# A change to a kernel

A Trainium2 kernel in Tile for eight cores. Each change is traced through the code before it is run; then its result is given, and at the end why.

## The inputs

From the reference program:

~~~python
D_MODEL = 2048
BATCH = 1
SEQ = 256
DEPTH = 1
GRID_W = 64
CTX_LEN = 256
D_FF = 5632
N_MOD = 9
RET_HEADS = 8
RET_DK = 64
RET_DV = 128
RET_CHUNK = 128
RET_ROPE_BASE = 10000.0
MLA_HEADS = 8
MLA_Q_RANK = 512
MLA_KV_RANK = 256
MLA_NOPE = 128
MLA_ROPE = 64
MLA_V = 128
AXIAL_BASE = 10000.0
Q_BLOCK = 128
RMS_EPS = 1e-6
GN_EPS = 1e-5
MIX_OUT = RET_HEADS * RET_DV + MLA_HEADS * MLA_V
SPLITS = (RET_HEADS * RET_DK, RET_HEADS * RET_DK, RET_HEADS * RET_DV, RET_HEADS * RET_DV,
          MLA_Q_RANK, MLA_KV_RANK, MLA_ROPE)
MIX_IN = sum(SPLITS)
kernel_name = "hymba_retention_mla_macaron_dit"
_drawn_inputs = setup_float32
def setup_float32(seed: int = 0) -> dict:
    key = jax.random.key(0)
    ks = jax.random.split(key, 24)
    f32 = jnp.float32
    def nrm(k, shape, scale):
        return jax.random.normal(k, shape, f32) * scale
    gam = 1.0 - 2.0 ** (-5.0 - jnp.arange(RET_HEADS, dtype=f32))
    decay_logit = jnp.log(gam) - jnp.log1p(-gam)
    return {
        "x": nrm(ks[0], (BATCH, SEQ, D_MODEL), 1.0),
        "c": nrm(ks[1], (BATCH, D_MODEL), 1.0),
        "ctx": nrm(ks[2], (BATCH, CTX_LEN, D_MODEL), 1.0),
        "c_ctx": nrm(ks[3], (D_MODEL,), 1.0),
        "ada_w": nrm(ks[4], (DEPTH, D_MODEL, N_MOD * D_MODEL), 0.5 * D_MODEL ** -0.5),
        "ada_b": nrm(ks[5], (DEPTH, N_MOD * D_MODEL), 0.02),
        "norm1_g": 1.0 + nrm(ks[6], (DEPTH, D_MODEL), 0.02),
        "ffn1_w_in": nrm(ks[7], (DEPTH, D_MODEL, 2 * D_FF), D_MODEL ** -0.5),
        "ffn1_w_out": nrm(ks[8], (DEPTH, D_FF, D_MODEL), D_FF ** -0.5),
        "norm2_g": 1.0 + nrm(ks[9], (DEPTH, D_MODEL), 0.02),
        "mix_w_in": nrm(ks[10], (DEPTH, D_MODEL, MIX_IN), D_MODEL ** -0.5),
        "ret_decay_fwd": decay_logit[None, :] + nrm(ks[11], (DEPTH, RET_HEADS), 0.05),
        "ret_decay_bwd": decay_logit[None, :] + nrm(ks[12], (DEPTH, RET_HEADS), 0.05),
        "mla_q_norm_g": 1.0 + nrm(ks[13], (DEPTH, MLA_Q_RANK), 0.02),
        "mla_w_uq": nrm(ks[14], (DEPTH, MLA_Q_RANK, MLA_HEADS * (MLA_NOPE + MLA_ROPE)), MLA_Q_RANK ** -0.5),
        "mla_kv_norm_g": 1.0 + nrm(ks[15], (DEPTH, MLA_KV_RANK), 0.02),
        "mla_w_ukv": nrm(ks[16], (DEPTH, MLA_KV_RANK, MLA_HEADS * (MLA_NOPE + MLA_V)), MLA_KV_RANK ** -0.5),
        "mix_w_out": nrm(ks[17], (DEPTH, MIX_OUT, D_MODEL), MIX_OUT ** -0.5),
        "norm3_g": 1.0 + nrm(ks[18], (DEPTH, D_MODEL), 0.02),
        "ffn2_w_in": nrm(ks[19], (DEPTH, D_MODEL, 2 * D_FF), D_MODEL ** -0.5),
        "ffn2_w_out": nrm(ks[20], (DEPTH, D_FF, D_MODEL), D_FF ** -0.5),
        "final_norm_g": 1.0 + nrm(ks[21], (D_MODEL,), 0.02),
    }
def setup_float32(seed=0):
    import zlib
    import numpy as np
    out = dict(_drawn_inputs(seed))
    spreads = {}
    factors = {'ada_b': 2.892,
     'norm1_g': 8.0,
     'norm2_g': 8.0,
     'mla_q_norm_g': 8.0,
     'mla_w_uq': 2.944,
     'mla_kv_norm_g': 8.0,
     'norm3_g': 23.654,
     'final_norm_g': 7.788}
    for name, (base, spread) in spreads.items():
        noise = np.random.default_rng([zlib.crc32(name.encode()), seed]).standard_normal(out[name].shape)
        drawn = base * np.exp(spread * noise) if base else spread * noise
        out[name] = __import__('jax').numpy.asarray(drawn.astype(out[name].dtype))
    for name, factor in factors.items():
        out[name] = (out[name] * factor).astype(out[name].dtype)
    return out
def setup_inputs():
    return {k: jnp.asarray(v).astype(jnp.bfloat16) for k, v in setup_float32(0).items()}
~~~

## The kernel

This version passes the check below. Parts that the changes do not touch are left out, as marked.

~~~python
import math
import numpy as np
from concourse import mybir
import concourse.bass as bass
BF = mybir.dt.bfloat16
HF = mybir.dt.float16
F32 = mybir.dt.float32
F32R = mybir.dt.float32r
AF = mybir.ActivationFunctionType
OP = mybir.AluOpType
AX = mybir.AxisListType
ALL8 = ("core_a", "core_b", "hbm")
RG = [list(range(8))]
P = 128
D = 2048
FS = 704
EPS = 1e-6
GN_EPS = 1e-5
DEPTH = 4.4
MLA_SCALE = 192.0 ** -0.5
def input_shard_spec():
    return {
# ... lines 23 to 38 left out
C_COSR, C_SINR, C_TABQ, C_TABKC, C_TABKS = 0, 512, 1024, 1280, 1536
C_ROT, C_E, C_ER = 1792, 1856, 2112
C_END = 2368
# ... lines 42 to 71 left out
def kernel(tc, ins, outs):
    nc = tc.nc
    out = outs[0]
    sy, ve, sc_, gp, te = nc.sync, nc.vector, nc.scalar, nc.gpsimd, nc.tensor
    ET = mybir.EngineType
    import contextlib
    es = contextlib.ExitStack()
    with es:
# ... lines 80 to 82 left out
        def st(shape, dt, name, tag=None, bufs=None):
            kw = {}
            if tag:
                kw["tag"] = tag
            if bufs:
                kw["bufs"] = bufs
            return pool.tile(shape, dt, name=name, **kw)
        def bank(name, dt=F32, n=512):
            return pp.tile([P, n], dt, name=name, tag="b", bufs=8)
        mm_last = [None]
        def mm(o, l, r, start, stop):
            mm_last[0] = te.matmul(o, l, r, start=start, stop=stop, skip_group_check=True)
        dep_info = mybir.DependencyInfo(mybir.DependencyClass.Sync, mybir.DependencyReason.DATA)
        def gate(inst, dep):
            tc.add_manual_dep(inst.ins, dep.ins.name, dep_info, reason="queue order")
            return inst
        queued = []
        def ld(dst, src, cost, dep=None):
            d = sy.dma_start(out=dst, in_=src)
            total = (queued[-1][1] if queued else 0.0) + cost
            old = [q for q in queued if q[1] <= total - DEPTH]
            if old:
                gate(d, old[-1][0])
            if dep is not None:
                gate(d, dep)
            queued.append((d, total))
            return d
        cvec = st([P, 2, 16], BF, "cvec")
        sc_.dma_start(out=cvec[:, 0, :], in_=ins["c"][0].rearrange("(p k) -> p k", p=P))
        sc_.dma_start(out=cvec[:, 1, :], in_=ins["c_ctx"].rearrange("(p k) -> p k", p=P))
        xin = st([P, 4, 256], BF, "xin")
        sc_.dma_start(out=xin[:, 0:2, :], in_=ins["x"][0].rearrange("(t p) d -> p t d", p=P))
# ... lines 115 to 118 left out
        sc_.dma_start(out=rows[18:20, :], in_=ins["norm1_g"][0].rearrange("(h p) -> h p", p=P))
# ... lines 120 to 122 left out
        def load_ada(j, dep=None):
            tiles = []
            for hk in range(2):
                t = st([P, 8, 256], BF, f"ada{j}_{hk}", tag="ada", bufs=4)
                ld(t[:], aw[:, 8 * hk:8 * hk + 8, bass.ds(pid * 256 + D * j, 256)], 1.59, None if hk else dep)
                tiles.append(t)
            return tiles
        def load_ada_half(t, j, hk, dep=None):
            ld(t[:, 8 * hk:8 * hk + 8], aw[:, 8 * hk:8 * hk + 8, bass.ds(pid * 256 + D * j, 256)], 1.59, dep)
            return t[:, 8 * hk:8 * hk + 8]
        def load_win(wt, name, ks, dep=None):
            w = ins[name][0].rearrange("(k p) (g c) -> p k g c", p=P, g=2)
            for n, k in enumerate(ks):
                ld(wt[:, k], w[:, k, :, bass.ds(pid * FS, FS)], 1.09, dep if n == 0 else None)
        def load_wout(name, dep):
            wo = st([P, 8, 5, 256], BF, name + "_t", tag="wout")
            wh = st([P, 4, 256], BF, name + "_h", tag="wouth")
            w = ins[name][0].rearrange("(r f) c -> r f c", f=FS)
            for r in range(8):
                ld(wo[:, r], w[r, 0:640].rearrange("(i p) c -> p i c", p=P), 0.99, None if r else dep)
            w2 = ins[name][0].rearrange("(q e f) c -> e f q c", e=2, f=FS)
            for e in range(2):
                ld(wh[64 * e:64 * e + 64], w2[e, 640:704], 0.4)
            return wo, wh
        ada = {1: load_ada(1)}
# ... lines 148 to 150 left out
        ident = st([P, P], BF, "ident")
# ... lines 152 to 172 left out
        def bcast(cc, sem, dst, src, pat="R p f -> S p R f"):
            return cc.remote_dma_broadcast_einops(dst, src, remote_sem=sem, repeat=pat)
        def send_a2a(cc, sem, dst, src):
            inc = cc.remote_dma_broadcast_einops(dst, src, remote_sem=sem, rearrange="R p S f -> S p R f")
            cc.wait_inc(sem, inc, acquire=[dst])
        def send(cc, sem, dst, src, pat="R p f -> S p R f"):
            inc = bcast(cc, sem, dst, src, pat)
            cc.wait_inc(sem, inc, acquire=[dst])
        def rsqrt(dst, src, n):
            gp.tensor_tensor(dst, src, mhalf[:, 0:n], OP.pow)
        def rsqrt_sum(rcv, n, name):
            tot = st([P, n], F32, name + "t", tag="rst", bufs=3)
            r = st([P, n], F32R, name, tag="rs", bufs=6)
            ve.tensor_reduce(tot[:], rcv.rearrange("p r n -> p n r"), AX.X, OP.add)
            rsqrt(r[:], tot[:], n)
            return r
        def row_bcast(cols_, name):
            b = bank(name)
            for i in range(cols_.shape[1]):
                mm(b[:, 128 * i:128 * i + 128], cols_[:, i:i + 1].broadcast_to([P, P]), identr[:], i == 0, True)
            return b
        def warm(n, name):
            b = bank("warm" + name)
            for i in range(n):
                mm(b[:, 0:256], ident[:], xT[:, 0, 0:256], i == 0, i == n - 1)
# ... lines 198 to 210 left out
        if True:
# ... lines 212 to 221 left out
            def x_T(seg):
                for t in range(2 * seg, 2 * seg + 2):
                    for j in range(2):
                        te.transpose(px[:, 512 * j + 128 * t:512 * j + 128 * t + 128], xin[:, t, 128 * j:128 * j + 128], ident[:])
                ve.tensor_copy(xT[:, :, 256 * seg:256 * seg + 256],
                               px[:].rearrange("p (j f) -> p j f", j=2)[:, :, 256 * seg:256 * seg + 256])
# ... lines 228 to 233 left out
            ve.tensor_scalar(colp[:], cols[:, 0:18], 1.0, None, OP.add)
            def gemv(j, now=True, hs=(0, 1), g=None):
                g = g or bank(f"g{j}")
                for h in hs:
                    for k in range(16):
                        mm(g[:, 2 * h:2 * h + 2], ada[j][k // 8][:, k % 8, 128 * h:128 * h + 128], scc[:, k, :],
                           h == 0 and k == 0, k == 15)
                if now:
                    gemv_out(j, g)
                return g
            def gemv_out(j, g):
                for h in range(2):
                    c = 9 * h + j
                    src = g[h][:, 0:2] if isinstance(g, list) else g[:, 2 * h:2 * h + 2]
                    dst = mod[:, j, h, :]
                    if j in (1, 4, 7):
                        gcol = 18 + 2 * (j // 3) + h
                        ve.tensor_scalar(dst, src, colp[:, c:c + 1], cols[:, gcol:gcol + 1], OP.add, OP.mult)
                    elif j in (2, 8):
                        ve.tensor_scalar(dst, src, cols[:, c:c + 1], 32.0 if j == 2 else 0.5, OP.add, OP.mult)
                    else:
                        ve.tensor_scalar(dst, src, cols[:, c:c + 1], None, OP.add)
# ... lines 256 to 260 left out
            def scale_x(seg):
                for j in range(2):
                    ve.scalar_tensor_tensor(tmps[seg][:, j, :], xT[:, j, 256 * seg:256 * seg + 256],
                                            mod[:, 1, j, seg:seg + 1], rbx[seg][:, 0:256], OP.mult, OP.mult)
# ... lines 265 to 281 left out
            KS = [0, 2, 4, 6, 8, 10, 12, 14, 1, 3, 5, 7, 9, 11, 13, 15]
# ... lines 283 to 290 left out
            def ctx_in():
                rbx.append(row_bcast(rxc[:], "rbx1"))
                scale_x(1)
                sc_.activation(hss[1][:, 0, :], tmps[1][:, 0, :], AF.Identity, bias=mod[:, 0, 0, 1:2])
                ve.tensor_scalar(hss[1][:, 1, :], tmps[1][:, 1, :], mod[:, 0, 1, 1:2], None, OP.add)
# ... lines 296 to 320 left out
            def preload(func):
                sc_.activation(dum[:, 0:1], mhalf[:, 0:1], func)
# ... lines 323 to 352 left out
                def evac(i, b):
                    sg = st([P, 256], F32, f"sg{nm}{i}", tag="sg", bufs=2)
                    if i < 5:
                        sc_.activation(sg[:], b[:, 0:256], AF.Silu)
                        ve.scalar_tensor_tensor(a[:, i, :], b[:, 256:512], ascale, sg[:], OP.mult, OP.mult)
                    else:
                        sc_.activation(sg[64:128, :], b[0:64, 0:256], AF.Silu)
                        for e in range(2):
                            ve.scalar_tensor_tensor(a[64 * e:64 * e + 64, 5, :], b[64:128, 0:256], ascale, sg[64:128, :], OP.mult, OP.mult)
                def pair(i, b, k, first, last):
                    rhs = h[:, k // 2, (k % 2) * 256:(k % 2) * 256 + 256]
                    if i < 5:
                        mm(b[:, 0:256], wt[:, k, 0, 128 * i:128 * i + 128], rhs, first, last)
                        mm(b[:, 256:512], wt[:, k, 1, 128 * i:128 * i + 128], rhs, False, last)
                    else:
                        mm(b[0:64, 0:256], wt[:, k, 0, 640:704], rhs, first, last)
                        mm(b[64:128, 0:256], wt[:, k, 1, 640:704], rhs, first, last)
# ... lines 370 to 391 left out
            def late_cols():
                cps2 = bank("cps2", BF, 1024)
                te.transpose(cps2[:, 0:32], rows2[:], ident[0:32, 0:32])
                ve.tensor_copy(cols[:, 20:28], cps2[:, 0:8])
                ve.tensor_copy(fng[:], cols[:, 24:26])
# ... lines 397 to 403 left out
            def load_mw(pieces, dep=None):
                for i, (lo, n, off) in enumerate(pieces):
                    for kh in range(2):
                        ld(mw[:, 8 * kh:8 * kh + 8, lo:lo + n], mwd[:, 8 * kh:8 * kh + 8, bass.ds(off, n)], n * 0.0114)
            load_mw(mwp)
        rr = {}
# ... lines 410 to 412 left out
                def mms(i, Ss, first, last):
                    for S in Ss:
                        if i < 5:
                            lhs, rhs = wout1[:, i, 256 * S + 128 * j:256 * S + 128 * j + 128], a[:, i, :]
                        else:
                            c0, e = 256 * (S % 4) + 128 * j, 64 * (S // 4)
                            lhs, rhs = wouth1[e:e + 64, c0:c0 + 128], a[e:e + 64, 5, :]
                        ob, oc = (bs[S // 2], 256 * (S % 2)) if S < 7 else (bs[4], 0)
                        mm(ob[:, oc:oc + 256], lhs, rhs, first and (S % 2 == 0 or S == 7), last)
                def out_copy(eng, q, n=512):
                    s0 = 2 * q if q < 4 else 7
                    return eng(ps[:, j, s0:s0 + n // 256, :].rearrange("p s f -> p (s f)"), bs[q][:, 0:n])
# ... lines 425 to 443 left out
        def x1_from(seg, src, j):
            ve.scalar_tensor_tensor(x1T[seg][:, j, :], src, mod[:, 2, j, seg:seg + 1],
                                    xT[:, j, 256 * seg:256 * seg + 256], OP.mult, OP.add)
        class Norm:
            def __init__(self, xt, seg, jsc, jsh, nm, hdt=HF, down=1.0):
                self.down = down
                self.xt, self.seg, self.jsc, self.jsh, self.nm, self.hdt = xt, seg, jsc, jsh, nm, hdt
                self.sq = st([P, 2, 256], BF, "sq" + nm, tag="sq", bufs=2)
            def square(self, j):
                self.last = sc_.activation(self.sq[:, j, :], self.xt[:, j, :], AF.Square, scale=D ** -0.5 * self.down)
            def sums(self, cc, sem, ssr):
                b = bank("ssp" + self.nm)
                for t in range(2):
                    for j in range(2):
                        mm(b[:, t:t + 1], self.sq[:, j, 128 * t:128 * t + 128], ones[:, 0:1], t == 0 and j == 0, j == 1)
                s = st([P, 2], F32, "ss" + self.nm, tag="ss", bufs=2)
                self.slast = ve.tensor_scalar(s[:], b[:, 0:2], EPS / 8 * self.down ** 2, None, OP.add)
                send(cc, sem, ssr[:], s[:])
                self.ssr = ssr
            def rstd(self):
                self.r = rsqrt_sum(self.ssr[:], 2, "r" + self.nm)
            def apply(self, cc, sem, dst):
                nm = self.nm
                rb = row_bcast(self.r[:], "rb" + nm)
                hs = st([P, 2, 256], self.hdt, "hs" + nm, tag="hs", bufs=2)
                for j in range(2):
                    tmp = st([P, 256], F32, f"ht{nm}{j}", tag="ht", bufs=2)
                    ve.scalar_tensor_tensor(tmp[:], self.xt[:, j, :], mod[:, self.jsc, j, self.seg:self.seg + 1],
                                            rb[:, 0:256], OP.mult, OP.mult)
                    last = sc_.activation(hs[:, j, :], tmp[:], AF.Identity, bias=mod[:, self.jsh, j, self.seg:self.seg + 1])
                send(cc, sem, dst[:], hs[:].rearrange("p j f -> p (j f)"))
                self.hlast = last
# ... lines 476 to 480 left out
        DOWN = 1.0 / 16.0
        ncx = Norm(x1T[1], 1, 4, 3, "c2", down=DOWN)
        ffn_out(ccA, ccA.sems[4:6], a_l, psl, rcl, "l", lambda j: j and gemv(2))
        def x1_sum(seg, rc, j, norm):
            t1a = st([P, 4, 256], HF, f"tr4{seg}{j}", tag="t1")
            ve.tensor_tensor(t1a[:], rc[:, j, 0:4], rc[:, j, 4:8], OP.add)
            t2a = st([P, 2, 256], HF, f"tr2{seg}{j}", tag="t2")
            ve.tensor_tensor(t2a[:], t1a[:, 0:2], t1a[:, 2:4], OP.add)
            t3a = st([P, 256], F32, f"tr1{seg}{j}", tag="ht", bufs=2)
            ve.tensor_tensor(t3a[:], t2a[:, 0], t2a[:, 1], OP.add)
            x1_from(seg, t3a[:], j)
            norm.square(j)
# ... lines 493 to 506 left out
        with tc.collective(replica_groups=RG, sems=14,
# ... lines 508 to 510 left out
            def ctx_half(j):
                x1_sum(1, rcc, j, ncx)
                return ve.tensor_scalar(zc[:, j, 0:256], x1T[1][:, j, :], mod[:, 4, j, 1:2], None, OP.mult)
            def ctx_send(j):
                send(cc, sm[(3, 13)[j]], h2c[:, j], zc[:, j, :])
            def mid_ctx():
                nl.sums(cc, sm[11], ssl)
                nl.rstd()
                gemv(3)
                gemv(4)
                ve.tensor_scalar(mod[:, 4, :, 1], mod[:, 4, :, 1], DOWN, None, OP.mult)
                for j in range(2):
                    ve.tensor_copy(zc[:, j, 256:257], mod[:, 3, j, 1:2])
            ctab = st([P, C_END], HF, "ctab_s")
            ld(ctab[:], nc.inline_tensor(_const_table(), name="ctab")[:, :], 1.8)
# ... lines 526 to 537 left out
            def sct(shape, nm):
                n = int(np.prod(shape[1:]))
                if spos[1] + n > 4096:
                    spos[0], spos[1] = spos[0] + 1, 0
                if scr[spos[0]] is None:
                    scr[spos[0]] = st([P, 4096], HF, f"scr{spos[0]}", tag=stags[spos[0]])
                v = scr[spos[0]][0:shape[0], spos[1]:spos[1] + n]
                spos[1] += n
                return v if len(shape) == 2 else v.rearrange("p (a f) -> p a f", a=shape[1])
            pB, pA = bank("pB"), bank("pA")
            qk = sct([64, 512], "qk")
            cks = sct([64, 256], "cks")
            cqs = sct([64, 256], "cqs")
            vret = sct([P, 4, 128], "vret")
            rgs = sct([P, 2, 128], "rgs")
            qkr = sct([64, 512], "qkr")
            ckp = sct([P, 2, 512], "ckp")
            qn = sct([P, 256], "qn")
            qro = sct([P, 256], "qro")
            knT = sct([P, 512], "knT")
            kr = sct([P, 512], "kr")
            vm = sct([P, 4, 128], "vm")
            qkc = sct([64, 256], "qkc")
            ckc = sct([P, 256], "ckc")[64:128]
            yb = sct([P, 2, 128], "yb")
            ms = sct([P, 256], "ms")
            mr = sct([P, 256], "mr")
# ... lines 565 to 567 left out
            for k in range(16):
                mm(pB[:, 0:256], mw[:, k, 128:256], hk(h2l, k), k == 0, k == 15)
            sc_.activation(cks[:], pB[64:128, 0:256], AF.Copy, scale=cols[64:128, 27:28])
            send(cc, sm[4], rkl, cks[:])
            ve.tensor_copy(qk[:, 256:512], pB[0:64, 0:256])
            sc_.activation(sqB[64:96, :], pB[64:96, 0:256], AF.Square, scale=256 ** -0.5)
            for k in range(16):
                mm(pA[:, 0:256], mw[:, k, 0:128], hk(h2l, k), k == 0, k == 15)
            sc_.activation(cqs[:], pA[64:128, 0:256], AF.Copy, scale=cols[64:128, 26:27])
            send(cc, sm[5], rcq, cqs[:])
            ve.tensor_copy(qk[:, 0:256], pA[0:64, 0:256])
            sc_.activation(sqA[64:128, :], pA[64:128, 0:256], AF.Square, scale=512 ** -0.5)
            load_win(win2, "ffn2_w_in", KS[0:8])
            def lat_mid(j):
                if j:
                    return
                ada[6] = load_ada(6, rr["ev"])
                load_win(win2, "ffn2_w_in", KS[8:9])
                pcs = bank("pcs")
                for tt in range(2):
                    mm(pcs[:, tt:tt + 1], sqA[64:128, 128 * tt:128 * tt + 128], ones[64:128, 0:1], tt == 0, True)
                for tt in range(2):
                    mm(pcs[:, 2 + tt:3 + tt], sqB[64:128, 128 * tt:128 * tt + 128], ones[64:128, 0:1], False, True)
                pcv = st([P, 4], F32, "pcv")
                ve.tensor_scalar(pcv[:], pcs[:, 0:4], EPS / 8, None, OP.add)
                send(cc, sm[6], pcl[:], pcv[:])
                prot = rr["prot"] = bank("prot")
                mm(prot[0:64, :], ctab[0:64, C_ROT:C_ROT + 64], qk[:], True, True)
            def mid_c(j):
                if j:
                    ctx_half(0)
                    rr["ql"] = rsqrt_sum(pcl[:], 4, "rql")
            ffn_out(cc, sm[0:2], a_c, psc, rcc, "c", lat_mid, mid_c)
            ctx_send(0)
            rkvl = rr["ql"][:, 2:4]
            ve.tensor_copy(lat[64:128, 0:2048].rearrange("p (r f) -> p r f", r=8)[:, 0:8:2, :], rcq[:, 1:8:2, :])
            for a in range(4):
                (sc_.copy if a % 2 else ve.tensor_copy)(ckp[32 * a:32 * a + 32, :, 0:256], rkl[0:32, a:8:4, :])
            def proj_v(t, pv, ks):
                for k in ks:
                    mm(pv[:, 0:256], h2l[:, k // 2, (k % 2) * 256 + 128 * t:(k % 2) * 256 + 128 * t + 128],
                       mw[:, k, 256:512], k == 0, k == 15)
            def evac_v(t, pv):
                ve.tensor_copy(vret[:, t, :], pv[:, 0:128])
                sc_.activation(rgs[:, t, :], pv[:, 128:256], AF.Silu)
            pv0, pv1 = bank("pv0"), bank("pv1")
            proj_v(0, pv0, range(16))
            rbq = row_bcast(rr["ql"][:], "rbq")
            sc_.activation(rbs[:, 0:256], rbq[:, 0:256], AF.Copy, scale=MLA_SCALE)
            load_win(win2, "ffn2_w_in", KS[9:10], sc_.copy(rbs[:, 256:512], rbq[:, 256:512]))
            ctx_half(1)
            ctx_send(1)
            tabr = st([P, 256], F32, "tabr", tag="t2")
            ve.tensor_tensor(tabr[:], ctab[:, C_TABQ:C_TABQ + 256], rbs[:, 0:256], OP.mult)
            evac_v(0, pv0)
            pq = bank("pq")
            for m in range(2):
                for k in range(4):
                    mm(pq[:, 256 * m:256 * m + 256], wuq[:, k, 128 * m:128 * m + 128],
                       lat[:, 512 * k:512 * k + 256], m == 0 and k == 0, k == 3)
            pk = bank("pk")
            for k in range(2):
                mm(pk[:, 0:256], wukv[:, k, 0:128], ckp[:, k, 0:256], k == 0, k == 1)
            proj_v(1, pv1, range(16))
            ncx.sums(cc, sm[2], ssc)
            load_win(win2, "ffn2_w_in", KS[10:12], ncx.slast)
            ada7 = st([P, 16, 256], BF, "ada7", tag="hl")
            ada[7] = [load_ada_half(ada7, 7, 0)]
            ve.tensor_tensor(knT[:, 0:256], pk[:, 0:256], rbs[:, 256:512], OP.mult)
            ve.tensor_tensor(qn[:], pq[:, 0:256], rbs[:, 0:256], OP.mult)
            ve.tensor_tensor(qro[:], pq[:, 256:512], tabr[:], OP.mult)
            evac_v(1, pv1)
            preload(AF.Exp)
            ncx.rstd()
            r1 = st([64, 512], F32, "r1", tag="t1")
            r2 = st([64, 512], F32, "r2", tag="t2")
            ve.tensor_tensor(r1[:], qk[:], ctab[0:64, C_COSR:C_COSR + 512], OP.mult)
            ve.tensor_tensor(r2[:], rr["prot"][0:64, :], ctab[0:64, C_SINR:C_SINR + 512], OP.mult)
            pBc = bank("pBc")
            def proj_c(ks):
                for k in ks:
                    mm(pBc[:, 0:257], mw[:, k, 128:256], h2c[:, k % 2, k // 2, :], k == 0, k == 15)
            proj_c(KS[0:8])
            pe1, pe2 = bank("pe1"), bank("pe2")
            for hh in range(2):
                mm(pe1[:, 0:256], ctab[32:64, C_E + 128 * hh:C_E + 128 * hh + 128], rkl[32:64, hh, :], hh == 0, hh == 1)
            for hh in range(2):
                mm(pe2[:, 0:256], ctab[32:64, C_ER + 128 * hh:C_ER + 128 * hh + 128], rkl[32:64, hh, :], hh == 0, hh == 1)
            k1 = st([P, 256], F32, "k1", tag="ht", bufs=2)
            k2 = st([P, 256], F32, "k2", tag="ht", bufs=2)
            proj_c(KS[8:16])
            rbc2 = row_bcast(ncx.r[:], "rbc2")
            prg = bank("prg")
            for t in range(2):
                mm(prg[:, 128 * t:128 * t + 128], rgs[:, t, :], ident[:], t == 0, True)
            rgT = st([P, 256], HF, "rgT")
            rs_ = [bank("rs0"), bank("rs1")]
            def ret_scores(half):
                for e in range(2):
                    lhs = qkr[:, 256 + 128 * e:384 + 128 * e] if half == 0 else qkc[:, 128 * e:128 * e + 128]
                    mm(rs_[half][:, 256 * e:256 * e + 256], lhs, qkr[:, 0:256], e == 0, True)
            def ret_decay(half):
                ve.tensor_tensor(sd[:, 2 * half:2 * half + 2, :].rearrange("p a f -> p (a f)"), rs_[half][:],
                                 dec[:, 2 * half:2 * half + 2, :].rearrange("p a f -> p (a f)"), OP.mult)
            R2 = st([P, 256], F32, "R2", tag="sg", bufs=2)
            sc_.copy(R2[:], rbc2[:, 0:256])
            sc_.copy(k1[:], pe1[:, 0:256])
            sc_.copy(k2[:], pe2[:, 0:256])
            gp.tensor_tensor(k1[:], k1[:], ctab[:, C_TABKC:C_TABKC + 256], OP.mult)
            shc = st([P, 3], F32, "shc")
            ve.tensor_copy(shc[:, 0:1], pBc[:, 256:257])
            ve.tensor_scalar(shc[:, 1:2], pBc[:, 256:257], cols[:, 27:28], None, OP.mult)
            ve.tensor_scalar(shc[:, 2:3], pBc[:, 256:257], 256 ** -0.5, None, OP.mult)
            pvc = [bank("pvc0"), bank("pvc1")]
# ... lines 682 to 684 left out
            shs = st([P, 1], F32R, "shs")
            tB = st([P, 256], F32, "tB", tag="sg", bufs=2)
            ve.tensor_tensor(tB[:], pBc[:, 0:256], R2[:], OP.mult)
            ve.tensor_copy(shs[:], pvs[:, 0:1])
            sc_.activation(ckc, tB[64:128, :], AF.Identity, scale=cols[64:128, 27:28], bias=shc[64:128, 1:2])
            send(cc, sm[7], rkc, ckc)
            gp.tensor_tensor(k2[:], k2[:], ctab[:, C_TABKS:C_TABKS + 256], OP.mult)
            sqc_last = sc_.activation(sqC[64:96, :], tB[64:96, :], AF.Square, scale=256 ** -0.5, bias=shc[64:96, 2:3])
            ve.tensor_scalar(qkc[:], tB[0:64, :], shc[0:64, 0:1], None, OP.add)
            ve.tensor_tensor(qkr[:], r1[:], r2[:], OP.add)
            shr = st([P, 128], F32, "shr", tag="sg", bufs=2)
            def ctx_v(t, ks=range(16)):
                for k in ks:
                    mm(pvc[t][:, 0:128], h2c[:, k % 2, k // 2, 128 * t:128 * t + 128], mw[:, k, 256:384], k == 0, k == 15)
            def ctx_v_out(t):
                ve.scalar_tensor_tensor(vret[:, 2 + t, :], pvc[t][:, 0:128], ncx.r[:, t:t + 1], shr[:], OP.mult, OP.add)
            ctx_v(0)
            ret_scores(0)
            pcs2 = bank("pcs2")
            for tt in range(2):
                mm(pcs2[:, tt:tt + 1], sqC[64:128, 128 * tt:128 * tt + 128], ones[64:128, 0:1], tt == 0, True)
            pcv2 = st([P, 2], F32, "pcv2")
            pc_last = ve.tensor_scalar(pcv2[:], pcs2[:, 0:2], EPS / 8, None, OP.add)
            send(cc, sm[8], pcc[:], pcv2[:])
            gp.tensor_tensor(kr[:, 0:256], k1[:], k2[:], OP.add)
            ret_decay(0)
            pvr = row_bcast(shs[:], "pvr")
            sc_.copy(shr[:], pvr[:, 0:128])
            ctx_v_out(0)
            for a, e in enumerate((ve.tensor_copy, ve.tensor_copy, ve.tensor_copy, sc_.copy)):
                e(ckp[32 * a:32 * a + 32, :, 256:512], rkc[0:32, a:8:4, :])
            rkvc = rsqrt_sum(pcc[:], 2, "rkvc")
            ret_scores(1)
            ret_decay(1)
            ctx_v(1)
            ctx_v_out(1)
            ada[7].append(load_ada_half(ada7, 7, 1, pc_last))
            wo = st([P, 16, 256], BF, "wo", tag="rcc")
            for kh in range(2):
                ld(wo[:, 8 * kh:8 * kh + 8], ins["mix_w_out"][0].rearrange("(k p) c -> p k c", p=P)[:, 8 * kh:8 * kh + 8], 1.6,
                   None)
            ada8 = st([P, 16, 256], BF, "ada8", tag="rcl")
            ada[8] = [load_ada_half(ada8, 8, 0)]
            g5 = gemv(5, False, (0,))
            pe3 = bank("pe3")
            for k in range(2):
                mm(pk[:, 256:512], wukv[:, k, 0:128], ckp[:, k, 256:512], False, k == 1)
            for hh in range(2):
                mm(pe3[:, 0:256], ctab[96:128, C_E + 128 * hh:C_E + 128 * hh + 128], lat[96:128, 2048 + 256 * hh:2304 + 256 * hh], hh == 0, hh == 1)
            py = bank("py")
            mv = st([P, 2, 2], F32, "mv")
            for t in range(2):
                for j in range(4):
                    mm(py[:, 128 * t:128 * t + 128], sd[:, j, 128 * t:128 * t + 128], vret[:, j, :], t == 0 and j == 0, j == 3)
            rbc = row_bcast(rkvc[:], "rbc")
            sc_.copy(rgT[:], prg[:, 0:256])
            sc_.copy(kr[:, 256:512], pe3[:, 0:256])
            rbcs = st([P, 256], F32, "rbcs", tag="t1")
            sc_.copy(rbcs[:], rbc[:, 0:256])
            gr = st([P, 2], F32, "gr")
            gv = st([P, 2], F32, "gv")
            nmg = st([P, 2], F32, "nmg")
            bsts = [st([P, 6], F32, f"bst{t}", tag="bst", bufs=2) for t in range(2)]
            for t in range(2):
                ve.bn_stats(bsts[t][:], py[:, 128 * t:128 * t + 128])
            for t in range(2):
                ve.bn_aggr(mv[:, t, :], bsts[t][:])
            ve.tensor_scalar(gv[:], mv[:, :, 1], GN_EPS, None, OP.add)
            nmean = st([P, 2], F32, "nmean")
            ve.tensor_scalar(nmean[:], mv[:, :, 0], -1.0, None, OP.mult)
            rsqrt(gr[:], gv[:], 2)
            gp.tensor_tensor(nmg[:], nmean[:], gr[:], OP.mult)
            ve.tensor_tensor(knT[:, 256:512], pk[:, 256:512], rbcs[:], OP.mult)
            pvm = bank("pvm")
            for t in range(4):
                for k in range(2):
                    mm(pvm[:, 128 * t:128 * t + 128], ckp[:, k, 128 * t:128 * t + 128], wukv[:, k, 128:256],
                       t == 0 and k == 0, k == 1)
            def vm_out(t):
                rv_ = rkvl[:, t:t + 1] if t < 2 else rkvc[:, t - 2:t - 1]
                sc_.activation(vm[:, t, :], pvm[:, 128 * t:128 * t + 128], AF.Copy, scale=rv_.bitcast(F32))
            for t in range(4):
                vm_out(t)
            for t in range(2):
                sc_.activation(yb[:, t, :], py[:, 128 * t:128 * t + 128], AF.Identity, scale=gr[:, t:t + 1], bias=nmg[:, t:t + 1])
            pos_ = [bank("psc0"), bank("psc1")]
            for t in range(2):
                mm(pos_[t][:], qro[:, 128 * t:128 * t + 128], kr[:], True, False)
            for t in range(2):
                mm(pos_[t][:], qn[:, 128 * t:128 * t + 128], knT[:], False, True)
            g6 = gemv(6, False)
            pyt = bank("pyt")
            for t in range(2):
                mm(pyt[:, 128 * t:128 * t + 128], yb[:, t, :], ident[:], t == 0, True)
            g7 = gemv(7, False, (0,))
            prs = []
            for t in range(2):
                nm_ = st([P, 1], F32, f"nm{t}", tag="nm", bufs=2)
                ve.tensor_reduce(nm_[:], pos_[t][:], AX.X, OP.max, negate=True)
                pr = sct([P, 512], "pr")
                rsum = st([P, 1], F32, f"rsum{t}", tag="rsum", bufs=2)
                sc_.activation(pr[:], pos_[t][:], AF.Exp, bias=nm_[:], accum_out=rsum[:])
                prs.append((pr, rsum))
            ve.tensor_tensor(mr[:], pyt[:, 0:256], rgT[:], OP.mult)
            send(cc, sm[9], mixr, mr[:])
            rinv = st([P, 2], F32R, "rinv")
            rbis = st([P, 256], F32, "rbis", tag="t1")
            pts, rbis_ps = [], []
            for t in range(2):
                with nc.allow_low_precision(reason="12-bit operand of the broadcast matmul"):
                    ve.reciprocal(rinv[:, t:t + 1], prs[t][1][:])
                pt = sct([P, 512], "pt")
                for h in range(2):
                    ppt = bank(f"ppt{t}{h}")
                    for kt in range(2):
                        c0 = 128 * kt
                        mm(ppt[:, c0:c0 + 128], prs[t][0][:, 256 * h + c0:256 * h + c0 + 128], ident[:], kt == 0, True)
                    (sc_.copy if h else ve.tensor_copy)(pt[:, 256 * h:256 * h + 256], ppt[:, 0:256])
                pts.append(pt)
                if t == 0:
                    warm(3, "r")
                rbi = row_bcast(rinv[:, t:t + 1], f"rbi{t}")
                sc_.copy(rbis[:, 128 * t:128 * t + 128], rbi[:, 0:128])
            for t in range(2):
                po = bank(f"po{t}")
                for kt in range(4):
                    mm(po[:, 0:128], vm[:, kt, :], pts[t][:, 128 * kt:128 * kt + 128], kt == 0, kt == 3)
                last_ms = ve.tensor_tensor(ms[:, 128 * t:128 * t + 128], po[:, 0:128], rbis[:, 128 * t:128 * t + 128], OP.mult)
            send(cc, sm[10], mixm, ms[:])
            gemv_out(6, g6)
            gemv(7, False, (1,), g7)
            gemv(5, False, (1,), g5)
            gemv_out(7, g7)
            gemv_out(5, g5)
            preload(AF.Silu)
            x2T = st([P, 2, 256], F32, "x2T", tag="x1c")
            n3 = Norm(x2T, 0, 7, 6, "l3")
            pm = [bank("pm0"), bank("pm1")]
            for j in range(2):
                for r in range(8):
                    mm(pm[j][:, 0:256], wo[:, r, 128 * j:128 * j + 128], mixr[:, r, :], r == 0, False)
            for j in range(2):
                for r in range(8):
                    mm(pm[j][:, 0:256], wo[:, 8 + r, 128 * j:128 * j + 128], mixm[:, r, :], False, r == 7)
                if j == 0:
                    ada[8].append(load_ada_half(ada8, 8, 1, last_ms))
            x1m = st([P, 2, 256], F32, "x1m", tag="di")
            m57 = st([P, 2], F32, "m57")
            ve.tensor_tensor(m57[:], mod[:, 5, :, 0], mod[:, 7, :, 0], OP.mult)
            for j in range(2):
                ve.tensor_scalar(x1m[:, j, :], x1T[0][:, j, :], mod[:, 7, j, 0:1], None, OP.mult)
            def mix_evac(j):
                ve.scalar_tensor_tensor(x2T[:, j, :], pm[j][:, 0:256], mod[:, 5, j, 0:1], x1T[0][:, j, :], OP.mult, OP.add)
                n3.square(j)
        ss3 = st([P, 8, 2], F32, "ss3")
# ... lines 840 to 843 left out
        with tc.collective(replica_groups=RG, sems=14,
# ... lines 845 to 849 left out
            for j in range(2):
                ve.scalar_tensor_tensor(z[:, j, 0:256], pm[j][:, 0:256], m57[:, j:j + 1], x1m[:, j, :], OP.mult, OP.add)
                send(cc, sm[1 + 10 * j], h3[:, j], z[:, j, :])
                mix_evac(j)
            warm(8, "f0")
            grow = st([P, 512], F32, "grow", tag="dec")
            g8row = grow[:, 0:128].bitcast(HF)
            pgn = row_bcast(fng[:], "pgn")
            g8 = gemv(8, False)
            n3.sums(cc, sm[0], ss3)
            x2b = st([P, 4, 256], HF, "x2b", tag="xin")[:, 0:2]
            sc_.copy(x2b, x2T[:])
            load_win(win2, "ffn2_w_in", KS[12:16], n3.slast)
            wout2, wouth2 = load_wout("ffn2_w_out", None)
            sc_.copy(grow[:, 256:512], pgn[:, 0:256])
            for h in range(2):
                sc_.copy(grow[64 * h:64 * h + 64, 128:256], pgn[64 * h:64 * h + 64, 128 * h:128 * h + 128])
            n3.rstd()
            gemv_out(8, g8)
            m8 = st([P, 2], F32R, "m8")
            ve.tensor_copy(m8[:], mod[:, 8, :, 0])
            def w_scale(e, r):
                e.tensor_tensor(wout2[:, r], wout2[:, r], g8row.unsqueeze(1).broadcast_to([P, 5, 256]), OP.mult)
            def wh_scale(e):
                e.tensor_tensor(wouth2[:], wouth2[:], g8row.unsqueeze(1).broadcast_to([P, 4, 256]), OP.mult)
# ... lines 875 to 877 left out
            def act_tile(m, i, bg, bu):
                lo, hi = (0, 128) if i < 5 else (0, 64)
                uo = 0 if i < 5 else 64
                gs = st([P, 2], F32, f"gs{i}", tag="gs", bufs=2)
                gm = st([P, 256], F32, f"gm{i}", tag="t1")
                um = st([P, 256], F32, f"um{i}", tag="t2")
                sg = st([P, 256], F32, f"sg2{i}", tag="sg", bufs=2)
                ve.tensor_copy(gs[lo:hi, 0:1], bg[lo:hi, 256:257])
                ve.tensor_tensor(gm[lo:hi], bg[lo:hi, 0:256], R3[lo:hi], OP.mult)
                sc_.activation(sg[uo:uo + hi], gm[lo:hi], AF.Silu, bias=gs[lo:hi, 0:1])
                ve.tensor_copy(gs[uo:uo + hi, 1:2], bu[uo:uo + hi, 256:257])
                ve.tensor_tensor(um[uo:uo + hi], bu[uo:uo + hi, 0:256], R3[uo:uo + hi], OP.mult)
# ... lines 890 to 896 left out
            def h3_mm(i, bg, bu, ns):
                lo, hi = (0, 128) if i < 5 else (0, 64)
                uo = 0 if i < 5 else 64
                for n in ns:
                    k = KS[n]
                    rhs = h3[:, k % 2, k // 2, :]
                    mm(bg[lo:hi, 0:257], win2[:, k, 0, 128 * i:128 * i + hi], rhs, n == 0, n == 15)
                    mm(bu[uo:uo + hi, 0:257], win2[:, k, 1, 128 * i:128 * i + hi], rhs, n == 0, n == 15)
            order = (5, 0, 1, 2, 3, 4)
            NE = 3
# ... lines 907 to 935 left out
            def store(q, n, lo, hi):
                t, d = TOK[n]
                o = out[0, 128 * t + d.start:128 * t + d.stop, :].rearrange("p (r f) -> p r f", r=8)
                return q.dma_start(out=o[:, lo:hi], in_=ots[n][d, lo:hi])
            def send_all(cc, sem, pairs):
                inc = 0
                for dst, src in pairs:
                    inc += bcast(cc, sem, dst, src)
                cc.wait_inc(sem, inc, acquire=[dst for dst, src in pairs])
            TOK = ((0, slice(0, 128)), (1, slice(0, 64)), (1, slice(64, 128)))
            fb = [None] * 3
            def chunk_mm(n):
# ... lines 948 to 956 left out
                for q in range(4):
                    for po_, c0, c1 in hs:
                        mm(b[po_:po_ + np_, 0:w], act2[0][:, 2 * q, 0, c], wouth2[:, q, c0:c1], False, False)
                for i in range(5):
                    m = i + 1
                    for r in range(8):
                        for po_, c0, c1 in hs:
                            mm(b[po_:po_ + np_, 0:w], act2[m // 2][:, r, m % 2, c], wout2[:, r, i, c0:c1], False, i == 4 and r == 7)
            def chunk_out(n):
                t, d = TOK[n]
# ... lines 967 to 971 left out
                sqf = st([P, 256], BF, f"sqf{n}", tag="yn", bufs=2)
                sc_.activation(sqf[:, 0:w], b[:, 0:w], AF.Square, accum_out=sfs[:, 0:1], scale=D ** -0.5)
                if n == 0:
                    ps_, pv_ = [(sfr[0][:], sfs[:])], [(yr[:, 0], ys[:])]
# ... lines 976 to 979 left out
                y = ve.tensor_tensor(ys[:, 0:w], b[:, 0:w], grow[:, 256:512] if n == 0 else grow[:, 128:256], OP.mult)
                for i, pair in enumerate(pv_):
                    send_all(cc, sm[(6, 7)[n] if n < 2 else 12 + i], [pair] if n != 1 else pv_)
                    if n == 1:
                        break
                return y
            def norm(n):
                d = TOK[n][1]
                tot = st([P, 1], F32, f"rft{n}", tag="rst", bufs=3)
                rf = st([P, 1], F32, f"rf{n}", tag="rs", bufs=6)
                ve.tensor_reduce(tot[d], sfr[n][d].rearrange("p r n -> p (r n)"), AX.X, OP.add)
                if n < 2:
                    gp.tensor_tensor(rf[d], tot[d], mhalf[d, 0:1], OP.pow)
                else:
                    sc_.activation(tot[d], tot[d], AF.Sqrt)
                    ve.reciprocal(rf[d], tot[d])
                return rf
            def scale(e, n, rf, lo, hi, c0=0, c1=256):
                d = TOK[n][1]
                if e is sc_:
                    e.activation(ots[n][d, lo:hi, c0:c1], yr[d, n, lo:hi, c0:c1], AF.Copy, scale=rf[d])
                else:
                    e.tensor_scalar(ots[n][d, lo:hi, c0:c1], yr[d, n, lo:hi, c0:c1], rf[d], None, OP.mult)
            chunk_mm(0)
            chunk_out(0)
            chunk_mm(1)
            rf0 = norm(0)
            scale(ve, 0, rf0, 0, 8)
            store(sy, 0, 0, 4)
            chunk_out(1)
            rf1 = norm(1)
            chunk_mm(2)
            last_y = chunk_out(2)
            gate(store(sy, 0, 4, 8), last_y)
            scale(ve, 1, rf1, 0, 8)
            store(sy, 1, 0, 8)
            rf2 = norm(2)
            for c0 in (0, 128):
                scale(sc_, 2, rf2, 6, 8, c0, c0 + 128)
                scale(ve, 2, rf2, 0, 6, c0, c0 + 128)
            store(sy, 2, 0, 8)
~~~

## The check

Each version is built for the chip and then run in the instruction-level simulator with its race detector on. The run must end, and the outputs must be finite and agree with the reference within bounds. A version can fail by a data race, a semaphore race, a deadlock, NaN or inf, wrong values, a read of memory that it has not written, or a refusal by the build. The simulator fills memory that was never written with NaN and refuses most reads of bytes that still belong to an earlier tile. Tile gives a tile its slot at its first write; tiles of one tag take their slots in the order in which the code first writes them, while other ready work may be reordered; a deadlock over slots is found when the kernel is built.

## Change 1, to the kernel above

~~~diff
--- before.py
+++ after.py
@@ -593,6 +593,11 @@
                 send(cc, sm[6], pcl[:], pcv[:])
                 prot = rr["prot"] = bank("prot")
                 mm(prot[0:64, :], ctab[0:64, C_ROT:C_ROT + 64], qk[:], True, True)
+                r1 = st([64, 512], F32, "r1", tag="t1")
+                r2 = st([64, 512], F32, "r2", tag="t2")
+                ve.tensor_tensor(r1[:], qk[:], ctab[0:64, C_COSR:C_COSR + 512], OP.mult)
+                ve.tensor_tensor(r2[:], prot[0:64, :], ctab[0:64, C_SINR:C_SINR + 512], OP.mult)
+                ve.tensor_tensor(qkr[:], r1[:], r2[:], OP.add)
             def mid_c(j):
                 if j:
                     ctx_half(0)
@@ -639,10 +644,6 @@
             evac_v(1, pv1)
             preload(AF.Exp)
             ncx.rstd()
-            r1 = st([64, 512], F32, "r1", tag="t1")
-            r2 = st([64, 512], F32, "r2", tag="t2")
-            ve.tensor_tensor(r1[:], qk[:], ctab[0:64, C_COSR:C_COSR + 512], OP.mult)
-            ve.tensor_tensor(r2[:], rr["prot"][0:64, :], ctab[0:64, C_SINR:C_SINR + 512], OP.mult)
             pBc = bank("pBc")
             def proj_c(ks):
                 for k in ks:
@@ -669,6 +670,7 @@
             def ret_decay(half):
                 ve.tensor_tensor(sd[:, 2 * half:2 * half + 2, :].rearrange("p a f -> p (a f)"), rs_[half][:],
                                  dec[:, 2 * half:2 * half + 2, :].rearrange("p a f -> p (a f)"), OP.mult)
+            ret_scores(0)
             R2 = st([P, 256], F32, "R2", tag="sg", bufs=2)
             sc_.copy(R2[:], rbc2[:, 0:256])
             sc_.copy(k1[:], pe1[:, 0:256])
@@ -691,15 +693,14 @@
             gp.tensor_tensor(k2[:], k2[:], ctab[:, C_TABKS:C_TABKS + 256], OP.mult)
             sqc_last = sc_.activation(sqC[64:96, :], tB[64:96, :], AF.Square, scale=256 ** -0.5, bias=shc[64:96, 2:3])
             ve.tensor_scalar(qkc[:], tB[0:64, :], shc[0:64, 0:1], None, OP.add)
-            ve.tensor_tensor(qkr[:], r1[:], r2[:], OP.add)
             shr = st([P, 128], F32, "shr", tag="sg", bufs=2)
             def ctx_v(t, ks=range(16)):
                 for k in ks:
                     mm(pvc[t][:, 0:128], h2c[:, k % 2, k // 2, 128 * t:128 * t + 128], mw[:, k, 256:384], k == 0, k == 15)
             def ctx_v_out(t):
                 ve.scalar_tensor_tensor(vret[:, 2 + t, :], pvc[t][:, 0:128], ncx.r[:, t:t + 1], shr[:], OP.mult, OP.add)
+            ret_decay(0)
             ctx_v(0)
-            ret_scores(0)
             pcs2 = bank("pcs2")
             for tt in range(2):
                 mm(pcs2[:, tt:tt + 1], sqC[64:128, 128 * tt:128 * tt + 128], ones[64:128, 0:1], tt == 0, True)
@@ -707,54 +708,57 @@
             pc_last = ve.tensor_scalar(pcv2[:], pcs2[:, 0:2], EPS / 8, None, OP.add)
             send(cc, sm[8], pcc[:], pcv2[:])
             gp.tensor_tensor(kr[:, 0:256], k1[:], k2[:], OP.add)
-            ret_decay(0)
+            ret_scores(1)
             pvr = row_bcast(shs[:], "pvr")
             sc_.copy(shr[:], pvr[:, 0:128])
+            sc_.copy(rgT[:], prg[:, 0:256])
+            ctx_v(1)
+            ret_decay(1)
             ctx_v_out(0)
-            for a, e in enumerate((ve.tensor_copy, ve.tensor_copy, ve.tensor_copy, sc_.copy)):
+            def ckp_c(a, e):
                 e(ckp[32 * a:32 * a + 32, :, 256:512], rkc[0:32, a:8:4, :])
+            ckp_c(0, ve.tensor_copy)
+            ckp_c(2, sc_.copy)
             rkvc = rsqrt_sum(pcc[:], 2, "rkvc")
-            ret_scores(1)
-            ret_decay(1)
-            ctx_v(1)
             ctx_v_out(1)
+            ckp_c(1, ve.tensor_copy)
+            ckp_c(3, ve.tensor_copy)
             ada[7].append(load_ada_half(ada7, 7, 1, pc_last))
             wo = st([P, 16, 256], BF, "wo", tag="rcc")
             for kh in range(2):
                 ld(wo[:, 8 * kh:8 * kh + 8], ins["mix_w_out"][0].rearrange("(k p) c -> p k c", p=P)[:, 8 * kh:8 * kh + 8], 1.6,
                    None)
             ada8 = st([P, 16, 256], BF, "ada8", tag="rcl")
-            ada[8] = [load_ada_half(ada8, 8, 0)]
             g5 = gemv(5, False, (0,))
             pe3 = bank("pe3")
-            for k in range(2):
-                mm(pk[:, 256:512], wukv[:, k, 0:128], ckp[:, k, 256:512], False, k == 1)
             for hh in range(2):
                 mm(pe3[:, 0:256], ctab[96:128, C_E + 128 * hh:C_E + 128 * hh + 128], lat[96:128, 2048 + 256 * hh:2304 + 256 * hh], hh == 0, hh == 1)
+            sc_.copy(kr[:, 256:512], pe3[:, 0:256])
+            rbc = row_bcast(rkvc[:], "rbc")
+            rbcs = st([P, 256], F32, "rbcs", tag="t1")
+            sc_.copy(rbcs[:], rbc[:, 0:256])
             py = bank("py")
             mv = st([P, 2, 2], F32, "mv")
             for t in range(2):
                 for j in range(4):
                     mm(py[:, 128 * t:128 * t + 128], sd[:, j, 128 * t:128 * t + 128], vret[:, j, :], t == 0 and j == 0, j == 3)
-            rbc = row_bcast(rkvc[:], "rbc")
-            sc_.copy(rgT[:], prg[:, 0:256])
-            sc_.copy(kr[:, 256:512], pe3[:, 0:256])
-            rbcs = st([P, 256], F32, "rbcs", tag="t1")
-            sc_.copy(rbcs[:], rbc[:, 0:256])
+            for k in range(2):
+                mm(pk[:, 256:512], wukv[:, k, 0:128], ckp[:, k, 256:512], False, k == 1)
             gr = st([P, 2], F32, "gr")
             gv = st([P, 2], F32, "gv")
-            nmg = st([P, 2], F32, "nmg")
             bsts = [st([P, 6], F32, f"bst{t}", tag="bst", bufs=2) for t in range(2)]
             for t in range(2):
                 ve.bn_stats(bsts[t][:], py[:, 128 * t:128 * t + 128])
             for t in range(2):
                 ve.bn_aggr(mv[:, t, :], bsts[t][:])
             ve.tensor_scalar(gv[:], mv[:, :, 1], GN_EPS, None, OP.add)
-            nmean = st([P, 2], F32, "nmean")
-            ve.tensor_scalar(nmean[:], mv[:, :, 0], -1.0, None, OP.mult)
             rsqrt(gr[:], gv[:], 2)
-            gp.tensor_tensor(nmg[:], nmean[:], gr[:], OP.mult)
             ve.tensor_tensor(knT[:, 256:512], pk[:, 256:512], rbcs[:], OP.mult)
+            pos_ = [bank("psc0"), bank("psc1")]
+            for t in range(2):
+                mm(pos_[t][:], qro[:, 128 * t:128 * t + 128], kr[:], True, False)
+            for t in range(2):
+                mm(pos_[t][:], qn[:, 128 * t:128 * t + 128], knT[:], False, True)
             pvm = bank("pvm")
             for t in range(4):
                 for k in range(2):
@@ -763,15 +767,6 @@
             def vm_out(t):
                 rv_ = rkvl[:, t:t + 1] if t < 2 else rkvc[:, t - 2:t - 1]
                 sc_.activation(vm[:, t, :], pvm[:, 128 * t:128 * t + 128], AF.Copy, scale=rv_.bitcast(F32))
-            for t in range(4):
-                vm_out(t)
-            for t in range(2):
-                sc_.activation(yb[:, t, :], py[:, 128 * t:128 * t + 128], AF.Identity, scale=gr[:, t:t + 1], bias=nmg[:, t:t + 1])
-            pos_ = [bank("psc0"), bank("psc1")]
-            for t in range(2):
-                mm(pos_[t][:], qro[:, 128 * t:128 * t + 128], kr[:], True, False)
-            for t in range(2):
-                mm(pos_[t][:], qn[:, 128 * t:128 * t + 128], knT[:], False, True)
             g6 = gemv(6, False)
             pyt = bank("pyt")
             for t in range(2):
@@ -781,10 +776,15 @@
             for t in range(2):
                 nm_ = st([P, 1], F32, f"nm{t}", tag="nm", bufs=2)
                 ve.tensor_reduce(nm_[:], pos_[t][:], AX.X, OP.max, negate=True)
+                if t == 0:
+                    for u in range(2):
+                        ve.tensor_scalar(yb[:, u, :], py[:, 128 * u:128 * u + 128], mv[:, u, 0:1], gr[:, u:u + 1], OP.subtract, OP.mult)
                 pr = sct([P, 512], "pr")
                 rsum = st([P, 1], F32, f"rsum{t}", tag="rsum", bufs=2)
                 sc_.activation(pr[:], pos_[t][:], AF.Exp, bias=nm_[:], accum_out=rsum[:])
                 prs.append((pr, rsum))
+                vm_out(2 * t)
+                vm_out(2 * t + 1)
             ve.tensor_tensor(mr[:], pyt[:, 0:256], rgT[:], OP.mult)
             send(cc, sm[9], mixr, mr[:])
             rinv = st([P, 2], F32R, "rinv")
@@ -811,6 +811,7 @@
                     mm(po[:, 0:128], vm[:, kt, :], pts[t][:, 128 * kt:128 * kt + 128], kt == 0, kt == 3)
                 last_ms = ve.tensor_tensor(ms[:, 128 * t:128 * t + 128], po[:, 0:128], rbis[:, 128 * t:128 * t + 128], OP.mult)
             send(cc, sm[10], mixm, ms[:])
+            ada[8] = [load_ada_half(ada8, 8, h, None if h else last_ms) for h in range(2)]
             gemv_out(6, g6)
             gemv(7, False, (1,), g7)
             gemv(5, False, (1,), g5)
@@ -826,8 +827,6 @@
             for j in range(2):
                 for r in range(8):
                     mm(pm[j][:, 0:256], wo[:, 8 + r, 128 * j:128 * j + 128], mixm[:, r, :], False, r == 7)
-                if j == 0:
-                    ada[8].append(load_ada_half(ada8, 8, 1, last_ms))
             x1m = st([P, 2, 256], F32, "x1m", tag="di")
             m57 = st([P, 2], F32, "m57")
             ve.tensor_tensor(m57[:], mod[:, 5, :, 0], mod[:, 7, :, 0], OP.mult)
@@ -1015,6 +1014,6 @@
             store(sy, 1, 0, 8)
             rf2 = norm(2)
             for c0 in (0, 128):
-                scale(sc_, 2, rf2, 6, 8, c0, c0 + 128)
-                scale(ve, 2, rf2, 0, 6, c0, c0 + 128)
+                scale(sc_, 2, rf2, 7, 8, c0, c0 + 128)
+                scale(ve, 2, rf2, 0, 7, c0, c0 + 128)
             store(sy, 2, 0, 8)
~~~

### Trace

1. The diff, hunk by hunk.
 - `lat_mid`: gains `r1` (tag "t1"), `r2` (tag "t2") and the `qkr` sum; `r2` reads the bank `prot`.
 - The old `r1`, `r2` lines go.
 - `ret_scores(0)` moves up to just after `ret_decay` is defined (bank `rs0`).
 - The old `qkr` add goes; `ret_decay(0)` moves ahead of `ctx_v(0)`.
 - `ret_scores(1)`, `ret_decay(1)`, `ctx_v(1)` and the `rgT` copy move up; the four `ckp` copies become `ckp_c(a, e)`, with a=2 on `sc_`.
 - The `ada8` first-half load leaves its place; `pe3`, `rbc`, `rbcs` come earlier; the second `pk` half moves after `py`.
 - `nmg` and `nmean` go; `pos_` moves before `pvm`.
 - The `vm_out` loop and the `yb` activations leave their place before `gemv(6)`.
 - The softmax loop gains `yb` by `ve.tensor_scalar` at t == 0, and two `vm_out` calls per trip.
 - Both `ada8` halves load after the `mixm` send, the first gated on `last_ms`.
 - The final `scale` split becomes 7 and 1 instead of 6 and 2.

2. Is `qkr` addressable and its slot live inside `lat_mid`? `sct` packs by columns: `qk` 0–512, `cks` to 768, `cqs` to 1024, `vret` to 1536, `rgs` to 1792, `qkr` to 2304. All are in `scr[0]`, which `sc_.activation(cks[:], ...)` has already written. `qk` is written by two `ve.tensor_copy` lines before `ffn_out`. `ctab` is loaded earlier. `prot` is written on the line just above. The body of `ffn_out` is left out, but `if j: return` limits this block to j == 0. The operands are one PSUM input at most (`prot[0:64]`) and SBUF inputs starting at partition 0. This closes.

3. Can "t1" or "t2" lock up? The new order is `r1`, `r2`, then `t1a`, `t2a` from `ctx_half(0)` and `ctx_half(1)`, `tabr`, and later `rbcs`. The last reader of `r1` and `r2` is the `qkr` add, traced before any of those and waiting only on `prot`. Each slot is therefore freed without needing a later tile.

4. Do the moved score and value products see written operands? `ret_scores(0)` uses only `qkr`. `ret_scores(1)` uses `qkc`, whose `ve.tensor_scalar(qkc[:], tB[0:64, :], ...)` still precedes it. `ctx_v_out(0)` follows `sc_.copy(shr[:], pvr[:, 0:128])`. `ckp_c` for a = 0, 2, 1, 3 covers partitions 0–31, 64–95, 32–63, 96–127, and all come before the `pk` and `pvm` matmuls on columns 256:512. `rgT` is allocated and `prg` written before the copy. This closes.

5. Is there bank starvation with eight "b" slots? Up to the values, `pk`, `pBc`, `pe1`, `pe2`, `rbc2`, `prg`, `rs0` make seven, and the scalar copies free `pe1`, `pe2` and `rbc2`. Later, `pe3` is freed by `kr` and `rbc` by `rbcs`; `pk` is freed by `knT[:, 256:512]`. At the first write of `g7` the live ones are `g5`, `py`, `psc0`, `psc1`, `pvm`, `g6`, `pyt`, `g7`: exactly eight. The next, `ppt00`, needs one free; `psc0` is released after its reduce and Exp, which need no further bank. No cycle appears in these counts.

6. Is the `yb` replacement arithmetic legal? The new line is `ve.tensor_scalar(yb[:, u, :], py[...], mv[:, u, 0:1], gr[:, u:u + 1], OP.subtract, OP.mult)`. It gives (py − mean)·gr, which equals the old scale and bias form. The two pointer scalars are both F32, and the Trainium skill (DVE scalar operands) requires that they share a dtype. The input is one PSUM tensor and the output is SBUF HF. The instruction is legal.

7. Where does `yb` stand relative to its reader? The hunk at old 763 ends with the context `g6 = gemv(6, False)`, `pyt = bank("pyt")`, `for t in range(2):`, which are old lines up to 777. The next hunk begins at old 781. Old lines 778 to 780 are unaltered: the `pyt` matmul, `g7 = gemv(7, False, (0,))`, and `prs = []`. The order after the change is therefore:
 - `mm(pyt[:, 0:128], yb[:, 0, :], ident[:], True, True)`
 - `mm(pyt[:, 128:256], yb[:, 1, :], ident[:], False, True)`
 - `g7`
 - loop t = 0: reduce, then `yb[:, 0, :]` and `yb[:, 1, :]` written.

 In the old code the two `sc_.activation(yb[:, t, :], ...)` lines stood above `pos_` and thus above the `pyt` matmuls. They have been removed.

8. Does any earlier line write those bytes? `yb = sct([P, 2, 128], "yb")` lies in `scr[1]`: `knT` 0–512, `kr` to 1024, `vm` to 1536, `qkc` to 1792, `ckc` to 2048, `yb` 2048–2304. The writers of `scr[1]` before `pyt` touch `knT`, `kr`, `qkc` and `ckc`; `vm` is also later now. No printed line writes columns 2048–2304. Lines 565 to 567 are left out, and nothing printed points to a `yb` write there; data in `yb` can only come from `py`, which is computed far later.

9. Could scheduling rescue it by running the DVE writes first? Dependencies follow the traced order: the `pyt` matmul reads `yb`, and the later `yb` write is a write after that read, so it must wait for the matmul. The order is thus fixed the wrong way, with no unordered pair between the two. Nothing blocks it either: `py` stays live until `yb`, `yb` waits for `pyt`, and `pyt` takes the seventh of eight banks. The matmul therefore executes and meets the unwritten `yb` columns as its stationary operand. Those bytes are either what the earlier tile of that `stags` tag left, or memory never written; both are reads that the check refuses.

10. The remaining places. `vm_out(0..3)` in the loop still precede the `po` matmuls. `mr` reads `pyt` and would carry the bad data to `mixr`. `ada[8]` is built as a list of two halves before `gemv(8, False)`; its slot "rcl" has no reader in between. The last `scale` pair covers 0–7 and 7–8 for both column halves, all that `store` reads of `ots[2]`.

11. Weighing. Slots, banks, legality and the moved score path close. The `pyt` matmul now precedes the only printed writer of `yb`, certainly and on every schedule, and the tracked order holds the writer back behind it. The forecast is that the run stops on that read of bytes not yet written in the `scr[1]` tile, ahead of any NaN or wrong value at the output.

Verdict before the run: it reads memory that it has not written, or goes out of bounds (chance of passing: 3 in 100).

### Result

The version read memory that it had not written, or went out of bounds.

~~~text
concourse.bass_interp.WorkerFailure: Worker process crashed during simulation: 1 (exit code 1), 2 (exit code 1), 3 (exit code 1), 4 (exit code 1), 5 (exit code 1), 6 (exit code 1), 7 (exit code 1), 8 (exit code 1)
Worker 1 raised RuntimeError: Attempt to read data for sbuf tensor scr1_1142 (id: 115) accessed memory that's potentially conflicting with
- h1c_147 (line 89, id: 27)
(The other workers' errors are in this exception's `raised`, and on stderr.)
~~~

## Trying a fix

Steps 7 to 9 found this fault. `scr1_1142` is the scratch tile that holds `yb`, and `h1c_147` is an earlier tile whose bytes it took over. The `pyt` matmuls must be traced after the `yb` write; moving them keeps that write between the two reduces.

~~~diff
--- before.py
+++ after.py
@@ -769,7 +769,4 @@
                 sc_.activation(vm[:, t, :], pvm[:, 128 * t:128 * t + 128], AF.Copy, scale=rv_.bitcast(F32))
             g6 = gemv(6, False)
-            pyt = bank("pyt")
-            for t in range(2):
-                mm(pyt[:, 128 * t:128 * t + 128], yb[:, t, :], ident[:], t == 0, True)
             g7 = gemv(7, False, (0,))
             prs = []
@@ -786,4 +783,7 @@
                 vm_out(2 * t)
                 vm_out(2 * t + 1)
+            pyt = bank("pyt")
+            for t in range(2):
+                mm(pyt[:, 128 * t:128 * t + 128], yb[:, t, :], ident[:], t == 0, True)
             ve.tensor_tensor(mr[:], pyt[:, 0:256], rgT[:], OP.mult)
             send(cc, sm[9], mixr, mr[:])
~~~

Both halves of `yb` are now written before the `pyt` matmuls read them, and `mr` still follows. `g7` takes the seventh bank and `pyt` the eighth; `yb` and both Exp calls need no further bank, so `psc0` and `psc1` free up for the `ppt` banks. The main risk is a second fault hidden by the first, in the moved score path or at a slot whose tag stands on a left-out line, such as that of `sd`. Chance of passing: 82 in 100.

The patched version passed the check.

The pass confirms the cause and the move. The patch cures the fault: the `pyt` matmuls now depend on the `yb` write. It was not run on a chip. It gives up the traced place of these matmuls ahead of `g7` and the softmax loop; the `yb` write could instead go before them. The forecast's risk at the tag of `sd` rested on a left-out line and did not appear.

## Why change 1 failed

Tile takes dependencies from the traced order, so a write traced after a read of the same bytes waits for that read. The checker refuses most reads of bytes that still belong to an earlier tile, the `pyt` matmul's read of `yb` among them. Before the change, the two `sc_.activation(yb[:, t, :], ...)` lines stood above the `pyt` matmuls; the change writes `yb` in the softmax loop, below them. On a chip, by the code's order, the matmuls would carry stale data into `pyt` and from there into `mr`, which is sent to all cores; not run.

The trace in hindsight. The forecast was right, and steps 7 to 9 decided it. The message settles the open choice of step 9, "what the earlier tile of that `stags` tag left, or memory never written": it was the earlier tile.

Step 5 holds: `prot`, `pq` and `pv1` have had their last readers before `rs0` is first written, so with `pk` the live banks there are seven; the patched version has the same bank order there and builds.

Step 8 holds: `qro` ends at column 3840 of `scr[0]`, from which the 512 columns of `knT` would pass 4096, so `knT` opens `scr[1]` and `yb` covers columns 2048 to 2303. Step 2 rested partly on the left-out body of `ffn_out`.

To carry over. When a producer is moved or rewritten to a later place, check every reader of its buffer that the diff leaves untouched between the old place and the new one. For a slice of a shared scratch tile, look for a writer of those columns, since a write elsewhere in the tile does not cover them.
